# A change to a kernel

A Trainium2 kernel in raw Bass. Each change is traced through the code before it is run; then its result is given, and at the end why.

## The inputs

From the reference program:

~~~python
D_MODEL = 2048
BATCH = 1
SEQ = 512
DEPTH = 1
N_META = 16
CHUNK = 64
N_HEADS_A = 8
HEAD_DIM_K = 128
HEAD_DIM_V = 128
QK_DIM = N_HEADS_A * HEAD_DIM_K
V_DIM = N_HEADS_A * HEAD_DIM_V
CONV_K = 4
POOL_WINDOWS = (2, 4, 8, 16)
N_POOL_GROUPS = 4
POOL_GROUP_DIM = 256
POOL_DIM = N_POOL_GROUPS * POOL_GROUP_DIM
FFN_DIM = -(-(8 * D_MODEL) // (3 * 256)) * 256
RMS_EPS = 1e-6
L2_EPS = 1e-6
IN_SIZES = (QK_DIM, QK_DIM, V_DIM, V_DIM, N_HEADS_A, N_HEADS_A, POOL_DIM, D_MODEL, D_MODEL)
IN_DIM = QK_DIM * 2 + V_DIM * 2 + N_HEADS_A * 2 + POOL_DIM + D_MODEL * 2
kernel_name = 'hybrid_gated_deltanet_multiscale_pool_block'
_drawn_inputs = setup_inputs
def setup_inputs(seed: int = 0) -> dict:
    key = jax.random.key(seed)
    ks = jax.random.split(key, 20)
    f32 = jnp.float32
    nrm = lambda k, shape, scale: jax.random.normal(k, shape, f32) * scale
    gain = lambda k, shape: 1.0 + 0.02 * jax.random.normal(k, shape, f32)
    dt_init = jnp.exp(jax.random.uniform(ks[5], (DEPTH, N_HEADS_A), f32, np.log(1e-3), np.log(1e-1)))
    return {
        'x': nrm(ks[0], (BATCH, SEQ, D_MODEL), 1.0),
        'meta_tokens': nrm(ks[1], (N_META, D_MODEL), 1.0),
        'norm_mix_w': gain(ks[2], (DEPTH, D_MODEL)),
        'w_in': nrm(ks[3], (DEPTH, D_MODEL, IN_DIM), D_MODEL ** -0.5),
        'conv_w': nrm(ks[4], (DEPTH, CONV_K, 2 * QK_DIM + V_DIM), CONV_K ** -0.5),
        'a_log': jnp.log(jax.random.uniform(ks[6], (DEPTH, N_HEADS_A), f32, 1.0, 16.0)),
        'dt_bias': dt_init + jnp.log(-jnp.expm1(-dt_init)),
        'o_norm_w': gain(ks[7], (DEPTH, HEAD_DIM_V)),
        'w_proj_a': nrm(ks[8], (DEPTH, V_DIM, D_MODEL), V_DIM ** -0.5),
        'pool_w': nrm(ks[9], (DEPTH, N_POOL_GROUPS, POOL_GROUP_DIM, POOL_GROUP_DIM), POOL_GROUP_DIM ** -0.5),
        'pool_scale': gain(ks[10], (DEPTH, POOL_DIM)),
        'w_proj_b': nrm(ks[11], (DEPTH, POOL_DIM, D_MODEL), POOL_DIM ** -0.5),
        'w_out': nrm(ks[12], (DEPTH, D_MODEL, D_MODEL), D_MODEL ** -0.5),
        'norm_ffn_w': gain(ks[13], (DEPTH, D_MODEL)),
        'w_ffn_gate': nrm(ks[14], (DEPTH, D_MODEL, FFN_DIM), D_MODEL ** -0.5),
        'w_ffn_up': nrm(ks[15], (DEPTH, D_MODEL, FFN_DIM), D_MODEL ** -0.5),
        'w_ffn_down': nrm(ks[16], (DEPTH, FFN_DIM, D_MODEL), FFN_DIM ** -0.5),
        'norm_final_w': gain(ks[17], (D_MODEL,)),
    }
def setup_inputs(seed=0):
    import zlib
    import numpy as np
    out = dict(_drawn_inputs(seed))
    spreads = {}
    factors = {'norm_mix_w': 3.821,
     'o_norm_w': 27.66,
     'pool_scale': 22.708,
     'norm_ffn_w': 14.935,
     'norm_final_w': 7.997}
    for name, (base, spread) in spreads.items():
        noise = np.random.default_rng([zlib.crc32(name.encode()), seed]).standard_normal(out[name].shape)
        drawn = base * np.exp(spread * noise) if base else spread * noise
        out[name] = __import__('jax').numpy.asarray(drawn.astype(out[name].dtype))
    for name, factor in factors.items():
        out[name] = (out[name] * factor).astype(out[name].dtype)
    return out
~~~

## The kernel

This version passes the check below. Parts that the changes do not touch are left out, as marked.

~~~python
from contextlib import ExitStack
from dataclasses import dataclass
import numpy as np
import concourse.bass as bass
from concourse import mybir
from concourse.alu_op_type import AluOpType as ALU
F32 = mybir.dt.float32
F32R = mybir.dt.float32r
ACT = mybir.ActivationFunctionType
AX = mybir.AxisListType
P = 128
META = 16
# ... lines 13 to 32 left out
UNIT = 256
# ... lines 34 to 61 left out
UNITS = 2 * PAIRS
STEADY = 4
A11, A12, S2, S1, S3, S4, A22 = range(7)
OUT_KAPPA, DN_KAPPA = (4, 4), (2, 4, 4, 4, 4, 4)
OUT_UNITS, DN_UNITS = 2 * len(OUT_KAPPA), 2 * len(DN_KAPPA)
ORDER = ("b11", "b21", "t2", "t1", "t3", "b22", "t4")
LAST_ORDER = ("b11", "b21", "t1", "t2", "b22", "t3", "t4")
H_11, H_12, H_22, H_21 = range(4)
READ = dict(b11=H_11, b21=H_11, t2=H_12, t1=H_22, t3=H_22, b22=H_12, t4=H_21)
COMBO = dict(b11=A11, b21=A12, t2=S2, t1=S1, t3=S3, b22=S4, t4=A22)
# ... lines 72 to 76 left out
class Rows:
    kappa: tuple
    b_bank: tuple
    group: int
    used: int
    sums: int
# ... lines 83 to 87 left out
    def units(self):
        return 2 * len(self.kappa)
    def first_pair(self, b):
        return sum(self.kappa[:b])
    def order(self, m):
        return LAST_ORDER if m == self.units() - 1 else ORDER
    def count(self, m, what):
        return 7 * m + self.order(m).index(what) + 1
OUT = Rows(OUT_KAPPA, (2, 2), G_OUT, G_OUT, 0, 0, (0,) * 6, (16,) * (TT + 1) + (0, 0), 0, 0)
DN = Rows(DN_KAPPA, (6, 2), HL0 + 4 * UNITS, USED0 + 7 * UNITS, 4 * OUT_UNITS, 7 * OUT_UNITS,
# ... lines 98 to 101 left out
x_diag x_turned x_weighted x_hi x_lo x_lo_v h_summed hi_ready lo_ready chunk_used a_done a_copied conv_step
# ... lines 103 to 110 left out
s_sum comb_sum comb_hi comb_lo comb_stored dn_t dn_read f_summed f_mean f_rms f_scaled out_stored t_done
evicted c_done silu ay_done hq_landed hq_first
""".split()
def hybrid_block(nc, x, meta_tokens, norm_mix_w, w_in, conv_w, a_log, dt_bias, o_norm_w, w_proj_a, pool_w,
                 pool_scale, w_proj_b, w_out, norm_ffn_w, w_ffn_gate, w_ffn_up, w_ffn_down, norm_final_w, out):
    ctx = ExitStack()
    with ctx:
        S = {n: ctx.enter_context(nc.semaphore(n)) for n in SEMAPHORES}
# ... lines 119 to 128 left out
        def place(name, shape, dtype=F32, at=None):
            size = int(np.prod(shape[1:])) * 4
            offset = top[0] if at is None else at
            if at is None:
# ... lines 133 to 294 left out
        def after(engine, name, count, before=0):
            if not (isinstance(count, int) and count <= 0):
                engine.wait_ge(S[name], before + count)
        def half_of(units, group):
            return HL0 + 4 * (units - 1) + group + 1
        BUFFERS = {"out": (out_raw, out_hi, out_lo, out_t1, out_t3, out_act, h),
                   "dn": (dn_raw, dn_hi, dn_lo, t1_buf, t3_buf, act_hl, hq)}
        def rows_buffers(st):
            return BUFFERS["out" if st is OUT else "dn"]
        def rows_block(st, m, i):
            x = 4 * m + i
            return rows_buffers(st)[0][x % 6], dn_landed[x % 6], st.raw_before[x % 6] + 16 * (x // 6 + 1)
# ... lines 307 to 310 left out
        def rows_bank(st, m, what):
            if what in ("t1", "b22"):
                return 4
            return st.b_bank[min(m, 1)] if what == "b21" else (0, 6)[m % 2]
        def rows_source(st, m, what):
            raws, _, _, t1, t3, _, _ = rows_buffers(st)
            return {"b11": rows_block(st, m, 0)[0], "t2": rows_block(st, m, 1)[0], "b21": rows_block(st, m, 2)[0],
                    "b22": rows_block(st, m, 3)[0], "t1": t1, "t4": t1, "t3": t3}[what]
# ... lines 319 to 335 left out
        sums = small[:, 40:56]
# ... lines 337 to 374 left out
        def _(sp):
            def load_x(u, src, rows):
                sp.dma_start(xt[u][0:rows, :], src).then_inc(x_landed[u], 16)
            def load(g, g_static, src, k):
                if not (isinstance(g, int) and g < SLOTS):
                    sp.wait_ge(S["lo_ready"], g - (SLOTS - 1))
                s = slot(g_static)
                sp.dma_start(raw[s][:].rearrange("p (k n) -> p k n", k=k), src).then_inc(landed[s], 16)
            for name, count in FREE.items():
                sp.sem_inc(S[name], count)
# ... lines 385 to 390 left out
                at += n
            for t in range(1, TT):
                load_x(t + 1, x_v[:, t, :], P)
            for c in range(4):
                load(c, c, w_in_v[:, c:KT:4, COL_K:COL_K + UNIT], 4)
            sp.dma_start(ab_raw[:, :, :], w_in_v[:, :, COL_AB:COL_AB + 2 * HEADS]).then_inc(S["ab_landed"], 16)
            sp.dma_start(alog_b[:, :], a_log[0].partition_broadcast(P)).then_inc(S["small_landed"], 16)
            sp.dma_start(dtb_b[:, :], dt_bias[0].partition_broadcast(P)).then_inc(S["small_landed"], 16)
            for first, end, col in ((1, N_KV, COL_K), (N_KV, N_A, -N_KV * UNIT)):
                with sp.Fori(first, end) as u:
                    for c in range(4):
                        load(G_A + 4 * u + c, c, w_in_v[:, c:KT:4, bass.ds(UNIT * u + col, UNIT)], 4)
            with sp.Fori(0, N_GATES) as u:
                for c in range(4):
                    load(G_GATES + 4 * u + c, c, w_in_v[:, c:KT:4, bass.ds(COL_GATES + UNIT * u, UNIT)], 4)
            with sp.Fori(0, N_POOL) as u:
                for c in range(4):
                    load(G_P + 4 * u + c, c, w_in_v[:, c:KT:4, bass.ds(COL_P + UNIT * u, UNIT)], 4)
            sp.wait_ge(S["state_ready"], 2 * CH + 1)
            sp.dma_start(poolw[:, :, :, :], pool_w[0].rearrange("g (k p) d -> p g k d", p=P)).then_inc(S["ab_landed"], 16)
            with sp.Fori(0, N_Z) as u:
                for c in range(4):
                    load(G_Z + 4 * u + c, c, w_in_v[:, c:KT:4, bass.ds(COL_Z + UNIT * u, UNIT)], 4)
            sp.wait_ge(S["gates_stored"], FREE["gates_stored"] + 16 * N_GATES)
            def merge_unit(u, first):
                for c in range(2):
                    load(G_MERGE + 4 * u + c, c, pa_v[:, 4 * c:4 * c + 4, bass.ds(UNIT * u, UNIT)], 4)
                for c in range(2):
                    load(G_MERGE + 4 * u + 2 + c, 2 + c, pb_v[:, 4 * c:4 * c + 4, bass.ds(UNIT * u, UNIT)], 4)
                if first:
                    sp.wait_ge(S["z_y"], FREE["z_y"] + 2 * N_Z)
                else:
                    sp.wait_ge(S["merged_sum"], FREE["merged_sum"] + 2 * u)
                sp.dma_start(gate_a[:, :, :], gates_v[:, bass.ds(2 * u, 2), :]).then_inc(ffn_landed[0], 16)
                sp.dma_start(gate_b[:, :, :], gates_v[:, bass.ds(KT + 2 * u, 2), :]).then_inc(ffn_landed[1], 16)
            def rows_load(st, m, i):
                v, b = (wo_v if st is OUT else fd_v), m // 2
                k0, k = st.first_pair(b), st.kappa[b]
                buf, sem, _ = rows_block(st, m, i)
                sp.dma_start(buf[:, 0:k, :], v[:, i // 2, k0:k0 + k, dn_cols(m % 2, i % 2)]).then_inc(sem, 16)
            def act_load(st, b, what):
                c, k0, k = COMBO[what], st.first_pair(b), st.kappa[b]
                buf = rows_buffers(st)[5][c]
                src = mg_dram if st is OUT else act_dram
                for hl in range(2):
                    sp.dma_start(buf[:, hl, 0:k, :].bitcast(F32),
                                 src[hl, (MG_OF if st is OUT else DRAM_OF)[c], k0:k0 + k].rearrange("k p t -> p k t")) \
                        .then_inc(act_landed[c], 16)
            def h_load(st, np_, places):
                for c in places:
                    t0, j = ((0, 0), (0, 1), (2, 1), (2, 0))[c]
                    dst = rows_buffers(st)[6][:, c, :, np_, :]
                    src = x_v[:, t0:t0 + 2, dn_cols(np_, j)] if st is OUT else h_dram[:, c, :, np_, :]
                    sp.dma_start(dst, src).then_inc(S[HQ_LANDED[np_]], 16)
            def rows_loads(st):
                for m in range(st.units()):
                    if st is OUT and m == 0:
                        sp.wait_ge(S["lo_ready"], st.group + st.count(m, "b11"))
                        rows_load(st, 1, 2)
                        sp.wait_ge(S["comb_stored"], MG_STORED)
                        act_load(st, 0, "t4")
                        sp.wait_ge(S["dn_t"], st.sums + 4)
                        sp.wait_ge(S["lo_ready"], st.group + st.count(m, "t2"))
                        rows_load(st, 1, 3)
                        h_load(st, 1, (H_11, H_12, H_22, H_21))
                        rows_load(st, 2, 0)
                        sp.wait_ge(S["lo_ready"], st.group + st.count(m, "b22"))
                        rows_load(st, 2, 1)
# ... lines 459 to 464 stand in the diff
                        if reload:
                            b = (m + 1) // 2
                            sp.wait_ge(S["chunk_used"], st.used + 7 * m + q + 1)
                            if q == 0:
                                sp.wait_ge(S["comb_stored"], st.pairs_before + 32 * (st.first_pair(b) + st.kappa[b]))
                            act_load(st, b, ORDER[q])
                    reload_act(0)
                    if m + 1 < st.units():
                        sp.wait_ge(S["dn_t"], st.sums + 4 * m + 4)
                        sp.wait_ge(S["lo_ready"], st.group + st.count(m, "t2"))
                        rows_load(st, m + 1, 3)
                    if m + 2 < st.units():
                        rows_load(st, m + 2, 0)
                    reload_act(1)
                    reload_act(2)
                    if m + 2 < st.units():
                        sp.wait_ge(S["lo_ready"], st.group + st.count(m, "b22"))
                        rows_load(st, m + 2, 1)
                    for q in range(3, 7):
                        reload_act(q)
            merge_unit(0, True)
            sp.wait_ge(S["chunk_used"], G_MERGE)
            rows_load(OUT, 0, 0)
            rows_load(OUT, 0, 1)
            sp.wait_ge(S["zb_lo"], HEADS)
            rows_load(OUT, 0, 3)
            early = OUT_KAPPA[0] + 2
            with sp.Fori(1, early) as u:
                merge_unit(u, False)
            sp.wait_ge(S["comb_stored"], 32 * OUT_KAPPA[0])
            act_load(OUT, 0, "b21")
            act_load(OUT, 0, "t2")
            with sp.Fori(early, N_MERGE) as u:
                merge_unit(u, False)
            sp.wait_ge(S["lo_ready"], G_OUT)
            act_load(OUT, 0, "b11")
            rows_load(OUT, 0, 2)
            sp.wait_ge(S["chunk_used"], G_OUT - 2)
            h_load(OUT, 0, (H_11, H_12, H_22, H_21))
            sp.wait_ge(S["chunk_used"], G_OUT)
            act_load(OUT, 0, "t1")
            rows_load(OUT, 1, 0)
            act_load(OUT, 0, "t3")
            rows_load(OUT, 1, 1)
            sp.wait_ge(S["merged_sum"], FREE["merged_sum"] + 2 * N_MERGE)
            act_load(OUT, 0, "b22")
            rows_loads(OUT)
            def ffn_load(j, g):
                v = (fg_v, fu_v)[g]
                cols = slice(UNIT * j, UNIT * (j + 1)) if isinstance(j, int) else bass.ds(UNIT * j, UNIT)
                for half in range(2):
                    rows = slice(HEADS * half, HEADS * (half + 1))
                    sp.dma_start(fraw[g][:, rows, :], v[:, rows, cols]).then_inc(ffn_landed[g], 16)
            sp.wait_ge(S["dn_t"], 4 * OUT_UNITS)
            sp.wait_ge(S["lo_ready"], G_OUT + OUT.count(OUT_UNITS - 1, "b21"))
            sp.wait_ge(S["chunk_used"], G_OUT + OUT.count(OUT_UNITS - 1, "b11"))
            ffn_load(0, 0)
            for c, what, sem in ((H_11, "b21", "gates_stored"), (H_12, "b22", "gates_stored"), (H_22, "t3", "h_stored"),
                                 (H_21, "t4", "h_stored")):
                sp.wait_ge(S["dn_read"], OUT.count(OUT_UNITS - 1, what))
                sp.dma_start(h_dram[:, c], h[:, c]).then_inc(S[sem], 16)
            sp.wait_ge(S["s_sum"], 4)
            sp.wait_ge(S["x_lo"], X0 // 2 + 4)
            ffn_load(0, 1)
            with sp.Fori(1, PAIRS) as j:
                for g in range(2):
                    sp.wait_ge(S["lo_ready"], half_of(2 * j + g - 1, 3))
                    ffn_load(j, g)
            sp.wait_ge(S["gates_stored"], STORED0 + 32)
            sp.wait_ge(S["h_stored"], 32)
            sp.wait_ge(S["lo_ready"], half_of(UNITS - 1, 3))
            rows_load(DN, 0, 0)
            rows_load(DN, 0, 1)
            sp.wait_ge(S["lo_ready"], half_of(UNITS, 3))
            rows_load(DN, 0, 2)
            rows_load(DN, 0, 3)
            sp.wait_ge(S["comb_stored"], MG_STORED + 32 * DN_KAPPA[0])
            for q, what in enumerate(ORDER):
                sp.wait_ge(S["chunk_used"], USED0 + 7 * (UNITS - 1) + min(q // 2 + 1, 4))
                act_load(DN, 0, what)
            sp.wait_ge(S["chunk_used"], USED0 + 7 * UNITS - 1)
            h_load(DN, 0, (H_22, H_21))
            h_load(DN, 1, (H_11, H_12, H_22, H_21))
            sp.wait_ge(S["chunk_used"], USED0 + 7 * UNITS)
            rows_load(DN, 1, 0)
            rows_load(DN, 1, 1)
            rows_loads(DN)
# ... lines 552 to 560 left out
        def _(pool):
# ... lines 562 to 572 left out
            def rms_of(u, rows, total, ready, count):
                pool.wait_ge(S[ready], count)
# ... lines 575 to 645 left out
                pool.tensor_copy(bcur[hf], b_all[:, row, :].rearrange("p o h -> p (o h)")).then_inc(S["staged"], 1)
            def gdn_pool(n, hf, following):
                v = 2 * n + hf
                pool.wait_ge(S["norms_summed"], 2 * v + 2)
                pool.tensor_tensor(norm_r[:, GH:], norm_e[:, GH:], minus_half[:, 0:GH], ALU.pow) \
                    .then_inc(S["norms_ready"], 1)
                pool.wait_ge(S["g_differenced"], v + 1)
                pool.tensor_tensor(B[9][:], B[9][:], over_heads(cap[:]), ALU.add).then_inc(S["g_masked"], 1)
                pool.wait_ge(S["norms_ready"], v + 1)
                pool.wait_ge(S["decay_exp"], v + 1)
                pool.tensor_tensor(B[9][:], B[9][:], heads_of(norm_r[:, GH:]), ALU.mult).then_inc(S["decay_ready"], 1)
                pool.wait_ge(S["beta_k_ready"], v + 1)
                pool.wait_ge(S["nt_ready"], v + 1)
                def level_mask(l):
                    if l == 1:
                        pool.wait_ge(S["pt_ready"], v + 1)
                    elif l >= 2:
                        pool.wait_ge(S["x_ready"], LEVELS * v + l - 1)
                    pool.tensor_tensor(mask_buf[l % 2][:], over_heads(levels[:, l, :]), heads_of(beta_k), ALU.mult) \
                        .then_inc(S["mask_ready"], 1)
                pool.tensor_tensor(B[11][:], B[10][:], over_heads(strict[:]), ALU.mult).then_inc(S["z_masked"], 1)
                level_mask(0)
                level_mask(1)
                pool.wait_ge(S["n_turned"], v + 1)
                for l in range(LEVELS):
                    pool.wait_ge(S["z_ready"], (LEVELS + 1) * v + l + 1)
                    pool.tensor_tensor(kept[:], B[11][:], over_heads(keep[:, l, :]), ALU.mult).then_inc(S["z_kept"], 1)
                    if l + 2 < LEVELS:
                        level_mask(l + 2)
                    if l == 3 and following is not None:
                        stage(*following)
                pool.wait_ge(S["o_mean"], v + 1)
                pool.tensor_tensor(orms, omean, minus_half[:, 0:GH], ALU.pow).then_inc(S["o_rms"], 1)
            stage(0, 0)
            pool.wait_ge(S["qkv_ready"], FREE["qkv_ready"] + 2 * N_A)
            with pool.Fori(0, CH - 1) as n:
                gdn_pool(n, 0, (n, 1))
                gdn_pool(n, 1, (n + 1, 0))
            gdn_pool(CH - 1, 0, (CH - 1, 1))
            gdn_pool(CH - 1, 1, None)
            pool.wait_ge(S["state_ready"], 2 * CH + 1)
            step = [0]
            def chained(ins):
                step[0] += 1
                ins.then_inc(S["window_step"], 1)
                pool.wait_ge(S["window_step"], step[0])
            for i in range(HEADS):
                pool.wait_ge(S["p_copied"], FREE["p_copied"] + i + 1)
                g = i // 2
                src = p_in[:, i, :]
                for l in range(g + 1):
                    s = 1 << l
                    dst = win[l % 2]
                    chained(pool.tensor_tensor(dst[:, 2 * s - 1:TOK], src[:, 2 * s - 1:TOK], src[:, s - 1:TOK - s],
                                               ALU.add))
                    src = dst
                mean = win[(g + 1) % 2]
                chained(pool.tensor_scalar(mean[:, META:TOK], src[:, META:TOK], 1.0 / (2 << g), None, ALU.mult))
                chained(pool.tensor_tensor(pooled[:, i, :], mean[:, META:TOK], p_in[:, i, META:TOK], ALU.subtract))
            pool.memset(minus_half[:, 8:9], -0.5).then_inc(S["pooled_ready"], 1)
            with pool.Fori(0, N_MERGE) as u:
                for m in range(2):
                    pool.wait_ge(S["yb_gated"], FREE["yb_gated"] + 2 * u + m + 1)
                    after(pool, "comb_stored", 32 * u)
                    dst = mg[:, (M_A11, M_A12)[m]:(M_A21, M_A22)[m] + 1, :]
                    pool.tensor_tensor(dst, gate_a[:, m, :].rearrange("p (i n) -> p i n", i=2),
                                       gate_b[:, m, :].rearrange("p (i n) -> p i n", i=2), ALU.add) \
                        .then_inc(S["merged_sum"], 1)
# ... lines 714 to 719 stand in the diff
                    .then_inc(S["f_rms"], 1)
        @block.scalar
        def _(act):
            def split(g, g_static, whi=whi, wlo=wlo):
                s = slot(g_static)
                if isinstance(g, int):
                    act.wait_ge(landed[s], 16 * (g // SLOTS + 1))
                    if g >= SLOTS:
                        act.wait_ge(S["chunk_used"], g - (SLOTS - 1))
                else:
                    act.wait_ge(landed[s], 4 * (g - g_static % SLOTS) + 16)
                    act.wait_ge(S["chunk_used"], g - (SLOTS - 1))
                act.activation(whi[s][:], raw[s][:], ACT.Copy).then_inc(S["hi_ready"], 1)
            def square_tile(u):
                rows = META if u == 0 else P
                act.wait_ge(x_landed[u], 16)
                if u > 0:
                    act.wait_ge(S["x_squared"], u)
                act.activation(x_junk[0:rows, :], xt[u][0:rows, :], ACT.Square, accum_out=ssq[0:rows, u:u + 1]) \
                    .then_inc(S["x_squared"], 1)
            def hi_quads(u, ybuf, cols, n):
                for q in range(4):
                    act.wait_ge(S["x_weighted"], 4 * u + q + 1)
                    act.activation(hn_hi[:, 4 * q:4 * q + 4, cols], ybuf[q][:, :, 0:n], ACT.Copy).then_inc(S["x_hi"], 1)
            for u in range(3):
                square_tile(u)
            act.wait_ge(S["rows_turned"], 1)
            act.activation(vec_a[:], PS[:, 0, 0:CONV * 3 * HEADS], ACT.Copy).then_inc(S["vectors_ready"], 1)
            act.activation(vec_b[:], PS[:, 1, 0:2 * KT + HEADS + 1], ACT.Copy).then_inc(S["vectors_ready"], 1)
            for u in range(TT + 1):
                if 3 <= u + 2 <= TT:
                    square_tile(u + 2)
                hi_quads(u, xy, x_tokens(u), META if u == 0 else P)
                if u >= 2:
                    split(u - 2, u - 2)
            split(SLOTS - 1, SLOTS - 1)
            act.wait_ge(S["ab_landed"], 16)
            act.activation(ab_h, ab_raw[:], ACT.Copy).then_inc(S["ab_hi"], 1)
            def a_unit(u, q, beside=lambda c: None):
                for c in range(4):
                    beside(c)
                    if c == 3:
                        for m in range(2):
                            act.wait_ge(*unit_tile(m, "a_done", u, G_A + 4 * u + 3))
                            act.wait_ge(S["conv_done"], FREE["conv_done"] + 2 * u + m - 1)
                            act.activation(conv_in[m][:, CONV - 1:CONV - 1 + TOK].rearrange("p (a b) -> p a b", a=2),
                                           PS[:, 2 * m:2 * m + 2, 0:HALF], ACT.Copy).then_inc(S["a_copied"], 1)
                    split(G_A + 4 * u + c + 4, c)
                for m in range(2):
                    act.wait_ge(S["conv_done"], FREE["conv_done"] + 2 * u + m + 1)
                    act.activation(tile_of(qkv, first_tile(u, q) + m), conv_acc[m][:], ACT.Silu).then_inc(S["qkv_ready"], 1)
            a_unit(0, False)
            act.wait_ge(S["logits_copied"], 1)
            act.activation(b_all[:], lg[:, :, 0:HEADS], ACT.Sigmoid).then_inc(S["ab_act"], 1)
            act.wait_ge(S["small_landed"], 32)
            act.activation(alog_b[:], alog_b[:], ACT.Exp).then_inc(S["ab_act"], 1)
            act.wait_ge(S["ab_vec"], 2)
            act.activation(ab_t[1][:], ab_t[1][:], ACT.Exp).then_inc(S["ab_act"], 1)
            act.wait_ge(S["ab_act"], 3)
            act.activation(ab_t[2][:], ab_t[1][:], ACT.Ln, bias=1.0).then_inc(S["ab_act"], 1)
            with act.Fori(1, N_KV) as u:
                a_unit(u, False)
            with act.Fori(N_KV, N_A - N_BESIDE) as u:
                a_unit(u, True)
            def meta_act():
                act.wait_ge(S["meta_pe"], 1)
                act.activation(m_square, PS[:, 7, 0:P], ACT.Square).then_inc(S["meta_act"], 1)
                act.wait_ge(S["meta_vec"], 8)
# ... lines 788 to 799 left out
            def gdn_act(n, hf):
# ... lines 801 to 808 left out
                act.activation(egc, sums[:, h0:h0 + GH], ACT.Exp).then_inc(S["decays_small"], 1)
                act.activation(egl, sums[:, 8 + h0:8 + h0 + GH], ACT.Exp).then_inc(S["decays_small"], 1)
# ... lines 811 to 887 left out
            def rows_split(st, m, what):
                x, k = st.count(m, what) - 1, st.kappa[m // 2]
                if what in ("b11", "b21", "b22"):
                    _, sem, count = rows_block(st, m, ("b11", "", "b21", "b22").index(what))
                    act.wait_ge(sem, count)
                else:
                    act.wait_ge(S["dn_t"], st.sums + 4 * m + ("t1", "t3", "t2", "t4").index(what) + 1)
                if x >= 3:
                    act.wait_ge(S["chunk_used"], st.used + x - 2)
                elif st is OUT:
# ... lines 898 to 900 left out
                act.activation(rows_buffers(st)[1][x % 3][:, 0:k, :], rows_source(st, m, what)[:, 0:k, :], ACT.Copy) \
                    .then_inc(S["hi_ready"], 1)
            def merge_act(u, splits=True):
                for c in range(4):
                    if c == 3:
                        if not splits:
                            rows_split(OUT, 0, "b11")
                            rows_split(OUT, 0, "b21")
                            rows_split(OUT, 0, "t2")
# ... lines 910 to 924 left out
            def square_h(t, part):
                before, count = ((7 * (OUT_UNITS - 1), 0) if part == 0 else
                                 (0, OUT.count(OUT_UNITS - 1, ("b22", "t4")[t // 2])))
                act.wait_ge(S["dn_read"], before + count)
# ... lines 929 to 933 left out
            for m in range(OUT_UNITS):
                for q, what in enumerate(OUT.order(m)):
# ... lines 936 to 1031 left out
            def s_high(c, source, count):
                act.wait_ge(S["s_sum"], count)
# ... lines 1034 to 1056 left out
            for q, what in enumerate(ORDER):
                rows_split(DN, 0, what)
# ... lines 1059 to 1066 left out
            for m in range(1, DN_UNITS):
                for what in DN.order(m):
                    rows_split(DN, m, what)
            n = 0
            for m in (DN_UNITS - 2, DN_UNITS - 1):
                for t0, place_, read in ((0, H_11, 2), (0, H_12, 5), (2, H_22, 6), (2, H_21, 7)):
                    act.wait_ge(S["dn_read"], DN.read + 7 * m + (7 if m == DN_UNITS - 2 else read))
# ... lines 1074 to 1081 left out
        def _(dve):
            def split(g, g_static, whi=whi, wlo=wlo):
                s = slot(g_static)
                dve.wait_ge(S["hi_ready"], g + 1)
                dve.tensor_tensor(wlo[s][:], raw[s][:], whi[s][:].bitcast(F32), ALU.subtract).then_inc(S["lo_ready"], 1)
# ... lines 1087 to 1164 left out
            def meta_dve():
                count = [0]
                def meta(ins):
                    count[0] += 1
                    ins.then_inc(S["meta_vec"], 1)
                    dve.wait_ge(S["meta_vec"], count[0])
# ... lines 1171 to 1214 left out
            def gdn_dve(n, hf):
# ... lines 1216 to 1230 left out
                dve.tensor_copy(sums, PS[:, 4, 0:16]).then_inc(S["sums_copied"], 1)
                dve.wait_ge(S["sums_copied"], v + 1)
                dve.tensor_tensor(B[9][:], bank(3), heads_of(sums[:, h0:h0 + GH]), ALU.subtract) \
                    .then_inc(S["g_differenced"], 1)
                dve.tensor_tensor(gld, sums[:, 8 + h0:8 + h0 + GH], sums[:, h0:h0 + GH], ALU.subtract) \
# ... lines 1236 to 1337 left out
                    dve.wait_ge(S["zb_done"], i // 2 * 2 + 2)
                    dve.tensor_tensor(zb_lo[:, i, :], zb_y[i % 2], zb_hi[:, i, :].bitcast(F32), ALU.subtract) \
                        .then_inc(S["zb_lo"], 1)
            with dve.Fori(0, N_Z - 1) as u:
                z_unit(u, lambda c: None)
            z_unit(N_Z - 1, zb_tiles)
            def rows_sum(st, m, what):
                k, (t1, t3) = st.kappa[m // 2], (b[:, 0:st.kappa[m // 2], :] for b in rows_buffers(st)[3:5])
                b11, b12, b21, b22 = (rows_block(st, m, i) for i in range(4))
                w11, w12, w21, w22 = (b[0][:, 0:k, :] for b in (b11, b12, b21, b22))
                if what == "t1":
                    if m > 0:
                        dve.wait_ge(S["lo_ready"], st.group + st.count(m - 1, "t4"))
                    elif st is DN:
                        dve.wait_ge(S["chunk_used"], USED0 + 7 * (UNITS - 1) + 3)
                    dve.wait_ge(b11[1], b11[2])
                    dve.wait_ge(b12[1], b12[2])
                    ins = dve.tensor_tensor(t1, w11, w12, ALU.add)
                elif what == "t3":
                    if m > 0:
                        dve.wait_ge(S["lo_ready"], st.group + st.count(m - 1, "t3"))
                    elif st is DN:
                        dve.wait_ge(S["chunk_used"], USED0 + 7 * (UNITS - 1) + 4)
                    dve.wait_ge(b22[1], b22[2])
                    ins = dve.tensor_tensor(t3, w12, w22, ALU.add)
                elif what == "t2":
                    dve.wait_ge(S["dn_t"], st.sums + 4 * m + 2)
                    ins = dve.tensor_tensor(w12, t1, w22, ALU.add)
                else:
                    dve.wait_ge(b21[1], b21[2])
                    dve.wait_ge(S["dn_t"], st.sums + 4 * m + 3)
                    dve.wait_ge(S["lo_ready"], st.group + st.count(m, "t1"))
                    ins = dve.tensor_tensor(t1, w12, w21, ALU.add)
                ins.then_inc(S["dn_t"], 1)
            def rows_low(st, m, what):
                x, k = st.count(m, what) - 1, st.kappa[m // 2]
                _, his, los, _, _, _, _ = rows_buffers(st)
                dve.wait_ge(S["hi_ready"], st.group + x + 1)
                dve.tensor_tensor(los[x % 3][:, 0:k, :], rows_source(st, m, what)[:, 0:k, :], his[x % 3][:, 0:k, :].bitcast(F32),
                                  ALU.subtract).then_inc(S["lo_ready"], 1)
            def rows_read(st, m, q):
                what = st.order(m)[q]
                dst = rows_buffers(st)[6][:, READ[what], :, m % 2, :]
                first = rows_bank(st, m, what)
                dve.wait_ge(S["chunk_used"], st.used + 7 * m + q + 1)
                if st is DN and m % 2 == 0:
                    dve.wait_ge(*((S["hq_first"], 32) if READ[what] in (H_11, H_12) else (S["xr_landed"], st.hq_before + 32)))
                else:
                    dve.wait_ge(S[HQ_LANDED[m % 2]], st.hq_before + 16 * 4)
                if 7 * m + q > 0:
                    dve.wait_ge(S["dn_read"], st.read + 7 * m + q)
                dve.tensor_tensor(dst, dst, PS[:, first:first + 2, :], ALU.subtract if what in ("t2", "t3") else ALU.add) \
                    .then_inc(S["dn_read"], 1)
            def rows_begin(st):
                rows_sum(st, 0, "t1")
                if st is DN:
                    rows_low(st, 0, "b11")
                    yield
                rows_sum(st, 0, "t3")
                if st is OUT:
                    rows_low(st, 0, "b11")
                rows_sum(st, 0, "t2")
                if st is DN:
                    rows_low(st, 0, "b21")
                yield
            def rows_dve(st, beside=lambda m, q: None):
                for m in range(st.units()):
# ... lines 1405 to 1420 stand in the diff
                for c in range(4):
                    if c == 1:
                        for m in range(2):
                            dve.wait_ge(ffn_landed[0], 16 * u + 16)
                            dve.wait_ge(*unit_tile(m, "ya_done", u, G_MERGE + 4 * u + 1))
                            dve.scalar_tensor_tensor(gate_a[:, m, :], gate_a[:, m, :], 1.0, PS[:, 4 + m, :],
                                                     ALU.add, ALU.mult).then_inc(S["ya_gated"], 1)
                    if c == 3:
                        if not splits:
                            next(rows_begin(OUT))
                        for m in range(2):
                            dve.wait_ge(ffn_landed[1], 16 * u + 16)
                            dve.wait_ge(*unit_tile(m, "yb_done", u, G_MERGE + 4 * u + 3))
                            dve.wait_ge(S["ya_gated"], FREE["ya_gated"] + 2 * u + m + 1)
                            dve.scalar_tensor_tensor(gate_b[:, m, :], gate_b[:, m, :], 1.0, PS[:, 6 + m, :],
                                                     ALU.add, ALU.mult).then_inc(S["yb_gated"], 1)
                        if not splits:
                            rows_low(OUT, 0, "b21")
                            rows_low(OUT, 0, "t2")
                        dve.wait_ge(S["merged_sum"], FREE["merged_sum"] + 2 * u + 2)
                        dve.tensor_tensor(mg[:, M_S1, :], mg[:, M_A21, :], mg[:, M_A22, :], ALU.subtract).then_inc(S["mg_sum"], 1)
                        dve.tensor_tensor(mg[:, M_S3, :], mg[:, M_A11, :], mg[:, M_A21, :], ALU.subtract).then_inc(S["mg_sum"], 1)
                        dve.wait_ge(S["mg_sum"], 4 * u + 1)
                        dve.tensor_tensor(mg[:, M_S2, :], mg[:, M_S1, :], mg[:, M_A11, :], ALU.subtract).then_inc(S["mg_sum"], 1)
                        dve.wait_ge(S["mg_sum"], 4 * u + 3)
                        dve.tensor_tensor(mg[:, M_S4, :], mg[:, M_S2, :], mg[:, M_A12, :], ALU.add).then_inc(S["mg_sum"], 1)
                    if splits:
                        split(G_MERGE + 4 * u + c + 4, c, whi_m, wlo_m)
                dve.wait_ge(S["merged_hi"], u + 1)
                dve.scalar_tensor_tensor(mg_lo[:], mg[:, 0:7, :], 0.5, mg_hi[:].bitcast(F32), ALU.mult, ALU.subtract) \
                    .then_inc(S["merged_lo"], 1)
            with dve.Fori(0, N_MERGE - 1) as u:
                merge_dve(u)
            merge_dve(N_MERGE - 1, False)
            def sum_of_h(t):
                dve.wait_ge(S["x_squared"], SQ_H + TT + t + 1)
                dve.tensor_reduce(rms_a[:, TT + 1 + t:TT + 2 + t], ssq[:, 5 + 2 * t:7 + 2 * t], AX.X, ALU.add) \
                    .then_inc(S["h_summed"], 1)
            def t_pair(j, g):
                n = 2 * j + g
                dve.wait_ge(ffn_landed[g], GATE0 + 32 * j + 32)
                if isinstance(n, int) and n == 0:
                    dve.wait_ge(S["lo_ready"], HL0)
                else:
                    dve.wait_ge(S["chunk_used"], USED0 + 7 * n - 2)
                w = fraw[g][:]
                b12 = w[:, 0:HEADS, P:UNIT]
                row = w.ap[1][0]
                both_b = bass.AP(w.tensor, w.offset, [list(w.ap[0]), [HEADS * row + P, 2], [row, HEADS], [1, P]])
                dve.tensor_tensor(t13[:], both_b, b12.unsqueeze(1).broadcast_to([P, 2, HEADS, P]), ALU.add) \
                    .then_inc(S["t_done"], 1)
            def t_two(j, g):
                n = 2 * j + g
                dve.wait_ge(S["t_done"], 3 * (n + 1) - 2)
                after(dve, "chunk_used", 7 * n - 4, USED0)
                dve.tensor_tensor(two(t2s, n)[:], t13[:, 0, :, :], fraw[g][:, HEADS:KT, P:UNIT], ALU.add).then_inc(S["t_done"], 1)
            def t_four(j, g):
                n = 2 * j + g
                dve.wait_ge(S["t_done"], 3 * (n + 1) - 1)
                dve.tensor_tensor(fraw[g][:, 0:HEADS, P:UNIT], two(t2s, n)[:], fraw[g][:, HEADS:KT, 0:P], ALU.add) \
                    .then_inc(S["t_done"], 1)
            def t_sums(j, g):
                t_pair(j, g)
                t_two(j, g)
                t_four(j, g)
            def low_a(j, g):
                n = 2 * j + g
                dve.wait_ge(S["hi_ready"], half_of(n + 1, 0))
                dve.tensor_tensor(lo_a[:], fraw[g][:, :, 0:P], hi_a[:].bitcast(F32), ALU.subtract).then_inc(S["lo_ready"], 1)
            def low_2(n):
                dve.wait_ge(S["hi_ready"], half_of(n + 1, 1))
                dve.wait_ge(S["t_done"], 3 * (n + 1) - 0)
                dve.tensor_tensor(two(lo_2s, n)[:], two(t2s, n)[:], two(hi_2s, n)[:].bitcast(F32), ALU.subtract).then_inc(S["lo_ready"], 1)
            def low_b(n):
                dve.wait_ge(S["hi_ready"], half_of(n + 1, 2))
                dve.tensor_tensor(lo_b[:], t13[:].rearrange("p a k n -> p (a k) n"), hi_b[:].bitcast(F32), ALU.subtract) \
                    .then_inc(S["lo_ready"], 1)
            def low_c(n, g):
                dve.wait_ge(S["hi_ready"], half_of(n + 1, 3))
                dve.tensor_tensor(lo_c[:], fraw[g][:, :, P:UNIT], hi_c[:].bitcast(F32), ALU.subtract).then_inc(S["lo_ready"], 1)
# ... lines 1501 to 1614 left out
            begin_down = rows_begin(DN)
# ... lines 1616 to 1627 left out
            rows_dve(DN, beside_down)
            for q in range(4, 7):
                rows_read(DN, DN_UNITS - 1, q)
# ... lines 1631 to 1645 left out
        def _(pe):
# ... lines 1647 to 1661 left out
            def first_unit(g, halves, outs, done, last_tiles, beside=lambda c: None, between=lambda: None):
                for i in range(2):
# ... lines 1664 to 1666 left out
                    for c in range(4):
                        if i == 0:
                            pe.wait_ge(S["lo_ready"], g + c + 1)
# ... lines 1670 to 1684 left out
            def chunk_products(g, g_static, j, n_chunks, moving, outs, done, freed):
                s = slot(g_static)
                pe.wait_ge(S["lo_ready"], g + 1)
# ... lines 1688 to 1921 left out
            def rows_products(st, beside=lambda m, q: None):
                _, his, los, _, _, acts, _ = rows_buffers(st)
                for m in range(st.units()):
                    k = st.kappa[m // 2]
                    for q, what in enumerate(st.order(m)):
                        x, c, base = 7 * m + q, COMBO[what], rows_bank(st, m, what)
                        start = BANK_FREE[what] is None
                        pe.wait_ge(S["lo_ready"], st.group + x + 1)
                        pe.wait_ge(act_landed[c], st.act_before[c] + 32 * (m // 2 + 1))
                        if not start:
                            pe.wait_ge(S["dn_read"], st.read + st.count(m, BANK_FREE[what]))
                        elif m >= 2 or m == 1 and what == "t1" or m == 1 and what == "b21" and st is OUT:
                            back, last_of = {"b11": (2, "t4"), "b21": (1, "b21"), "t1": (1, "b22")}[what]
                            pe.wait_ge(S["dn_read"], st.read + st.count(m - back, last_of))
                        elif st is OUT:
                            if m == 1:
                                pe.wait_ge(S["yb_gated"], FREE["yb_gated"] + 2 * N_MERGE)
                            elif what == "t1":
                                pe.wait_ge(S["ya_gated"], FREE["ya_gated"] + 2 * N_MERGE)
                        elif m == 1:
                            if what == "b11":
                                pe.wait_ge(S["dn_read"], st.read + st.count(0, "b21"))
                            else:
                                pe.wait_ge(S["ay_done"], 2 * PAIRS)
                        elif what == "b11":
                            pe.wait_ge(S["silu"], 2 * PAIRS)
                        elif what == "t1":
                            pe.wait_ge(S["c_done"], 3 * UNITS)
                        for t in range(2):
                            out = PS[:, base + t, :]
                            for i in range(k):
# ... lines 1953 to 1956 left out
                                ins = pe.matmul(out, a_lo, w_hi, start=False, skip_group_check=True,
                                                stop=i == k - 1 and what in ("b21", "b22", "t4"))
                        ins.then_inc(S["chunk_used"], 1)
                        beside(m, q)
            BANK_FREE = {"b11": None, "t2": "b11", "t3": "t2", "t4": "t3", "b21": None, "t1": None, "b22": "t1"}
# ... lines 1962 to 1976 left out
            def unit_pe(j, g, first=False, beside=lambda: None):
                n = 2 * j + g
                a, b, c = (PS[:, 3 * g + i, 0:UNIT] for i in range(3))
                pe.wait_ge(S["lo_ready"], half_of(n + 1, 0))
# ... lines 1981 to 1985 left out
                pe.wait_ge(S["lo_ready"], half_of(n + 1, 1))
                pe.wait_ge(S["evicted"], 3 * (n + 1) - 2)
                product(S2, two(hi_2s, n), two(lo_2s, n), 0, a, False, False, first)
                pe.wait_ge(S["lo_ready"], half_of(n + 1, 2))
# ... lines 1990 to 1993 left out
                pe.wait_ge(S["lo_ready"], half_of(n + 1, 3))
# ... lines 1995 to 2007 left out
            rows_products(DN)
# ... lines 2009 to 2022 left out
~~~

## The check

Each version is built for the chip and then run in the instruction-level simulator with its race detector on. The run must end, and the outputs must be finite and agree with the reference within bounds. A version can fail by a data race, a semaphore race, a deadlock, NaN or inf, wrong values, a read of memory that it has not written, or a refusal by the build. The simulator fills memory that was never written with NaN and refuses most reads of bytes that still belong to an earlier tile. The race detector takes semaphore waits and drains, with what follows from them, as order. Queue order serves between TensorE's matmuls and transposes, except in the row-tile case below; on another engine it does not order a compute instruction's write after an earlier compute instruction's read, whatever the distance. It also counts as data races, when nothing orders them, two engines on one PSUM bank and 32-partition quadrant, reads included; two matmuls from different row tiles of one tiling mode into one bank and quadrant; and two Pool instructions in which different Q7 cores both read or both write the same 16 partitions, the cores being counted from each operand's start partition. A wait on an engine's compute instruction covers its earlier compute instructions. Most reads of SBUF or PSUM bytes last written under another tensor's name are refused, padding included.

## Change 1, to the kernel above

~~~diff
--- before.py
+++ after.py
@@ -459,6 +459,8 @@
                         continue
                     if m + 1 < st.units():
                         sp.wait_ge(S["lo_ready"], st.group + st.count(m, "b11"))
+                        if st is DN and m == 1:
+                            sp.wait_ge(S["dn_t"], st.sums + 4 * m + 1)
                         rows_load(st, m + 1, 2)
                     reload = m % 2 == 1 and m + 1 < st.units()
                     def reload_act(q):
@@ -714,6 +716,29 @@
             for i in range(2):
                 for t in range(2 * i, 2 * i + 2):
                     rms_of(TT + 1 + t, P, rms_a[:, TT + 1 + t:TT + 2 + t], "h_summed", t + 1)
+            def rows_sum(m, what):
+                k, (t1, t3) = DN.kappa[m // 2], (b[:, 0:DN.kappa[m // 2], :] for b in rows_buffers(DN)[3:5])
+                b11, b12, b21, b22 = (rows_block(DN, m, i) for i in range(4))
+                w11, w12, w21, w22 = (b[0][:, 0:k, :] for b in (b11, b12, b21, b22))
+                order = ("t1", "t3", "t2", "t4").index(what)
+                pool.wait_ge(S["dn_t"], DN.sums + 4 * m + order)
+                if what == "t1":
+                    pool.wait_ge(S["lo_ready"], DN.group + DN.count(m - 1, "t4"))
+                    pool.wait_ge(b11[1], b11[2])
+                    pool.wait_ge(b12[1], b12[2])
+                    ins = pool.tensor_tensor(t1, w11, w12, ALU.add)
+                elif what == "t3":
+                    pool.wait_ge(b22[1], b22[2])
+                    ins = pool.tensor_tensor(t3, w12, w22, ALU.add)
+                elif what == "t2":
+                    ins = pool.tensor_tensor(w12, t1, w22, ALU.add)
+                else:
+                    pool.wait_ge(b21[1], b21[2])
+                    pool.wait_ge(S["lo_ready"], DN.group + DN.count(m, "t1"))
+                    ins = pool.tensor_tensor(t1, w12, w21, ALU.add)
+                ins.then_inc(S["dn_t"], 1)
+            for what in ("t1", "t3", "t2", "t4"):
+                rows_sum(1, what)
             for t in range(TT):
                 pool.wait_ge(S["f_mean"], t + 1)
                 pool.tensor_tensor(rms[:, 9 + t:10 + t], rms_a[:, 9 + t:10 + t], minus_half[:, 0:1], ALU.pow) \
@@ -1405,16 +1430,17 @@
                     for q, what in enumerate(st.order(m)):
                         if m == 0 and q < (3 if st is OUT else 2):
                             continue
-                        if m > 0 and q == 0:
+                        own = st is OUT or m != 1
+                        if m > 0 and q == 0 and own:
                             rows_sum(st, m, "t1")
                             rows_sum(st, m, "t3")
-                        if what == "b21":
+                        if what == "b21" and own:
                             rows_sum(st, m, "t2")
                         x = 7 * m + q
                         if x >= 3:
                             rows_read(st, (x - 3) // 7, (x - 3) % 7)
                         rows_low(st, m, what)
-                        if q == 3:
+                        if q == 3 and own:
                             rows_sum(st, m, "t4")
                         beside(m, q)
             def merge_dve(u, splits=True):
~~~

### Trace

1. The hunks in order.
 - SP `rows_loads`: for DN at m = 1, a wait `dn_t >= st.sums + 5` before `rows_load(st, 2, 2)`.
 - Pool: a local `rows_sum(m, what)`, called with m = 1 for t1, t3, t2, t4, between the `h_summed` loop and the `f_mean` loop. It touches `dn_raw` slots, `t1_buf`, `t3_buf`, `dn_t`, `lo_ready` and `dn_landed`.
 - DVE `rows_dve`: `own` is false for DN m = 1, so DVE drops its four sums there. The removed waits are `lo_ready` for t4 and t3 of m = 0, the landings of the four blocks, `dn_t` +6 and +7, and `lo_ready` for t1 of m = 1.

2. SP hunk. `rows_block` gives x = 4m + i and slot x % 6. Unit 1 has w11 = x 4 slot 4, w12 = x 5 slot 5, w21 = x 6 slot 0, w22 = x 7 slot 1. `rows_load(DN, 2, 2)` is x 10, slot 4, so it overwrites w11 of unit 1. Its readers are the b11 split and low, and the t1 sum. In the old code the t1 sum sat ahead of the b11 low on DVE, so `lo_ready` covered it. Now it is on Pool. The new wait is `sums + 4*1 + 1`, the count after Pool's t1. The overwrite is ordered.

3. Other loads while unit 1 is live. `rows_load(2, 3)` is x 11, slot 5 (w12): it waits `dn_t >= sums + 8`, after t4, the last reader of w12, and `lo_ready` for t2. `rows_load(3, 0)` is x 12, slot 0 (w21): it follows that same dn_t wait, and t2's low comes after b21's. `rows_load(3, 1)` is x 13, slot 1 (w22): t3 and t2 are under dn_t 8, and the b22 low has its own wait. Loads issued at m = 0 go to x 6, 7, 8, 9, in slots 0 to 3, which are unit 0's blocks; DVE still sums unit 0. None reaches unit 1's data early.

4. Pool t1. It waits `dn_t >= sums + 4`, that is 16 + 4 = 20 with OUT_UNITS = 4, so all of unit 0's sums are complete. Then `lo_ready >= DN.group + count(0, "t4")` = group + 7, so the last low of unit 0 has read `t1_buf`; its ACT read came before through `hi_ready`. The landings are b11 at `raw_before + 16` (4 // 6 = 0) and b12 likewise. k = kappa[0] = 2, so `t1[:, 0:2, :]` is the range unit 0 wrote under the same name. The operands are fp32 in SBUF, a `tensor_tensor` add, which Pool already runs elsewhere in this kernel; no PSUM is involved.

5. Pool t3 has lost the explicit `lo_ready` wait for unit 0's t3. Can it overwrite `t3_buf` while the split or low of unit 0 reads it? ORDER puts t3 at index 4 and t4 at 6, so the group + 7 wait in t1 covers group + 5. It also waits dn_t +5 (t1 done) and b22 at `raw_before + 32` (x 7). It reads w12, which t1 found landed.

6. Pool t2 writes w12 in place. Its wait is dn_t +6, so t1 and t3, the earlier readers of w12, are complete. This also supplies the completion wait between Pool instructions that the Trainium skill's GPSIMD page requires where another core wrote the data. w22 was found landed in t3. The only later source use of slot 5 is ACT's t2 split, which waits `sums + 4 + 3`.

7. Pool t4 overwrites `t1_buf` with w12 + w21. It waits dn_t +7, b21 landed (x 6, `raw_before + 32`), and `lo_ready >= group + count(1, "t1")` = group + 11. That low is DVE's at q = 3, and the ACT split of t1 precedes it by `hi_ready`. Pool's own t2 read is covered by dn_t +7. Nothing still reads the old t1.

8. Is `dn_t` now a semaphore with unordered increments? DVE brings it to sums + 4, and Pool starts only there. Pool's four increments each wait for the one before. DVE's next increment is t1 of unit 2, which waits `lo_ready >= group + 14`. That low waited on `hi_ready` of the t4 split, and ACT's `rows_split` waited dn_t +8 (index 3 of t1, t3, t2, t4, plus 1). So DVE's ninth follows Pool's eighth through a chain. Every count has a single increment that can meet it.

9. Landing semaphores. Slot 4's next increment comes from x 10, after Pool's t1 passed its wait and after ACT's b11 split, through `lo_ready`. Slot 5's next, x 11, and slot 0's, x 12, follow dn_t +8. Slot 1's, x 13, follows dn_t +8 and the b22 low. No Pool wait can meet a later load's increment.

10. Does a cycle appear? Pool's t1 needs unit 0's seven lows, and those need DVE and ACT only. x 4 and x 5 are loaded before `rows_loads(DN)`, x 6 and x 7 at m = 0. SP's new wait needs Pool's t1, which needs no load behind that wait. On DVE, unit 1's b11 and b21 lows need no sums; the t2 low waits for ACT, which waits Pool's t2. Pool's t4 needs the t1 low at q = 3, and DVE reaches that after t2, with no need of t4. The reads placed between are unit 0's last ones and need `chunk_used` of unit 0 and unit 1's early products; for x = 10 that is product 7, b11. No cycle closes. `beside_down` is left out.

11. Pool's place in its program. The `h_summed` loop finishes on data from the OUT stage, before DN's unit 1. The next Pool work is `f_mean`, for the final norm, and the printed ACT squares feeding it wait `dn_read` of the last two units. So Pool is free at unit 1 and holds up nothing earlier.

12. Later users on DVE. Unit 2's t1 writes `t1_buf` with k = 4 after `lo_ready` group + 14, which through the t4 split implies Pool's dn_t +8, hence Pool's reads too. Unit 2's t3 waits `lo_ready` for t3 of unit 1, and Pool never reads `t3_buf`. `own` stays true for m = 0 and m >= 2, so t4 of unit 0 remains at q = 3 and no sum is doubled or missing.

13. Python scope and Q7 cores. `rows_block` and `rows_buffers` stand in the outer function, and the generators read a local `m`. The printed operands take every partition of their buffers, as DVE's do, so the same core serves the same 16 partitions throughout; the `place` calls are left out. The sums are the same fp32 adds in the same order.

14. Weighing. No fault was found. The riskiest new access is Pool's read of w11 in slot 4 against the reload of x 10, closed by `sp.wait_ge(S["dn_t"], st.sums + 4 * m + 1)`. Next is Pool's t3 write, closed by t1's group + 7 wait. The forecast is a pass, with the hidden `beside_down` as the remaining doubt.

Verdict before the run: it passes the check (chance of passing: 91 in 100).

### Result

The version passed the check. It also gave the right result on a Trainium2 chip.

## Why change 1 passed

A near version failed with a data race:

~~~text
RaceCondition: Single-core race (core 0)
WRITE(dn_raw4_247) without proper synchronization with prior op READ(dn_raw4_247) which is Pool instruction #348, but this WRITE is only synchronized with Pool instructions through #347. The current op is SDMA packets on HWDGE queue of SP (qSPDynamicHW) engines 0,1,2,3,4,5,6,7,8,9,10,11,12,13,14,15 (#380 on engine 0).
Prior Instruction I-1634 :  PL TensorTensor wait:S[dn_landed5]>=48 out=[dt.float32@t1_buf_242_set:[[2048, 128], [1, 1024]]] in=[dt.float32@dn_raw4_247_set:[[2048, 128], [1, 1024]], dt.float32@dn_raw5_248_set:[[2048, 128], [1, 1024]]] op=AluOpType.add  update:S[dn_t]++1
[cut]
~~~

From that version to this one:

~~~diff
--- before.py
+++ after.py
@@ -460,4 +460,6 @@
                     if m + 1 < st.units():
                         sp.wait_ge(S["lo_ready"], st.group + st.count(m, "b11"))
+                        if st is DN and m == 1:
+                            sp.wait_ge(S["dn_t"], st.sums + 4 * m + 1)
                         rows_load(st, m + 1, 2)
                     reload = m % 2 == 1 and m + 1 < st.units()
~~~

The easiest place to break is the reload of `dn_raw` slot 4. Unit 1's w11 is block 4·1 + 0 = 4, in slot 4. At m = 1 the SP issues `rows_load(st, m + 1, 2)`, block 10, into the same slot (10 % 6 = 4). Its old guard, `sp.wait_ge(S["lo_ready"], st.group + st.count(m, "b11"))`, counts a DVE increment. In the kernel before the change DVE ran `rows_sum(st, m, "t1")` ahead of the b11 low, so that increment also covered the sum's read of w11. With the sum on Pool, `lo_ready` says nothing of it.

The new `sp.wait_ge(S["dn_t"], st.sums + 4 * m + 1)` waits for Pool's t1 itself, count 16 + 5 = 21. The near version lacks only that wait and its `if`. Its message names the read: I-1634 adds dn_raw4 and dn_raw5 into t1_buf, then `update:S[dn_t]++1`, which is unit 1's t1. The write, on SP's queue into dn_raw4 and ordered only through Pool #347, is likely block 10.

The deciding rule is the check's: only semaphore waits and drains, with what follows from them, order a DMA write after another engine's read. The later reloads, blocks 11 to 13, already follow `st.sums + 4 * m + 4`.

The trace in hindsight. Step 2 decided it: block 10 reuses slot 4, `lo_ready` no longer covers the t1 read, and the new `dn_t` wait does. The near version's race confirms that. Step 6 is false where it says "The only later source use of slot 5 is ACT's t2 split": DVE's t2 low reads w12 through `rows_source`, and Pool's t4 reads it as well. Both are ordered, the low by `hi_ready` and t4 by its `dn_t` wait, so the verdict stands. Step 10 is false where it says that unit 0's lows "need DVE and ACT only": ACT's `rows_split` also waits for PE's `chunk_used` and for the landings of SP's loads, but for unit 0 none of these waits on Pool's t1, so no cycle closes there. Step 10 left `beside_down` open, step 11 rested on unprinted `f_mean` code, and step 13 noted the omitted `place` calls. The pass settles these for the simulator, and the chip run gave the right result.

To carry over. When a sum moves to another engine, check every buffer reload whose wait counted the old engine's later increment, since that wait covered the sum's reads only through the old engine's earlier instructions.
